# A change to a kernel

A Trainium2 kernel in Tile. Each change is traced through the code before it is run; then its result is given, and at the end why.

## The inputs

From the reference program:

~~~python
D_MODEL = 1024
BATCH = 1
SEQ = 512
DEPTH = 1
H_A = 8
DQK_A = D_MODEL // 16
DV_A = D_MODEL // 8
QK_A = H_A * DQK_A
V_A = H_A * DV_A
CHUNK = 64
CONV_K = 4
H_B = 8
HD_B = D_MODEL // 8
W_B = H_B * HD_B
QBLK = 128
D_FF = 4 * D_MODEL
EPS = 1e-6
IN_SIZES = (QK_A, QK_A, V_A, V_A, H_A, H_A, W_B, W_B, W_B, D_MODEL, D_MODEL)
IN_COLS = sum(IN_SIZES)
N_MIXERS = 2
RMS_EPS = 1e-6
GN_EPS = 1e-6
NEG_INF = -1e30
NSA_HEADS = 16
NSA_HEAD_DIM = 64
NSA_KV_GROUPS = 4
NSA_Q_PER_GROUP = NSA_HEADS // NSA_KV_GROUPS
NSA_WIDTH = NSA_HEADS * NSA_HEAD_DIM
NSA_KV_WIDTH = NSA_KV_GROUPS * NSA_HEAD_DIM
CMP_BLOCK = 32
CMP_STRIDE = 16
CMP_HIDDEN = 256
SLC_BLOCK = 64
SLC_TOPN = 16
SLC_Q_BLOCK = 32
WIN_SIZE = 512
WIN_Q_BLOCK = 128
FORCED_SCORE = 1e3
NSA_PROJ = NSA_WIDTH + 6 * NSA_KV_WIDTH + 3 * NSA_HEADS + 3 * NSA_WIDTH
REL_BUCKETS = 32
REL_MAX_DIST = 128
RET_HEADS = 4
RET_QK_DIM = 256
RET_V_DIM = 512
RET_QK_WIDTH = RET_HEADS * RET_QK_DIM
RET_CHUNK = 128
def setup_inputs(seed=0):
    out = dict(first_inputs(seed))
    for name, value in second_inputs(seed + 1).items():
        if name != "x":
            out[name + "_2"] = value
    return out
def setup_inputs(seed=0):
    import zlib
    import numpy as np
    out = dict(_drawn_inputs(seed))
    spreads = {}
    factors = {'b_gate': 8.0, 'sb_q_norm_g': 3.121, 'sb_k_norm_g': 2.911, 'nsa_cmp_k_pos_2': 2.681}
    for name, (base, spread) in spreads.items():
        noise = np.random.default_rng([zlib.crc32(name.encode()), seed]).standard_normal(out[name].shape)
        drawn = base * np.exp(spread * noise) if base else spread * noise
        out[name] = __import__('jax').numpy.asarray(drawn.astype(out[name].dtype))
    for name, factor in factors.items():
        out[name] = (out[name] * factor).astype(out[name].dtype)
    return out
~~~

## The kernel

This version passes the check below. Parts that the changes do not touch are left out, as marked.

~~~python
from contextlib import ExitStack
import numpy as np
import concourse.bass as bass
import concourse.tile as tile
from concourse import mybir
from concourse._compat import with_exitstack
F32 = mybir.dt.float32
F32R = mybir.dt.float32r
AF = mybir.ActivationFunctionType
OP = mybir.AluOpType
AX = mybir.AxisListType
PSUM = bass.MemoryType.PSUM
T = 512
D = 1024
KT = 8
EPS = 1e-6
NEG = -1e30
LOOKAHEAD = 3
FILL = 2100.0
LAG = 2
TAIL = 2
ZB = 5
MLAG = 2
COOL = 4
WARM = 12
SH = 2
FH = 2
POOL_FROM = 142
QB = 16
ENTER = 6
DLY = 3
NUMS = 3
LATE = 2
P_GMIX, P_GMLP, P_GPRE, P_GML, P_BGA, P_BGB = 0, 8, 16, 24, 32, 40
P_CONV, P_SBQ, P_SBK, P_BIF, P_POSK, P_POSV = 48, 80, 81, 82, 83, 115
NPRM = 147
C_ID, C_OH, C_OHC, C_MASKC, C_MASKR, C_VALID = 0, 128, 512, 1024, 1040, 1424
NCST = 1425
WIDTH = {"u": 544, "h": 512, "v": 560}
# ... lines 40 to 47 left out
    def pair(j):
        return [("p", "w_in", q_b + 256 * j, k_b + 256 * j, k) for k in range(4)]
    def gates(m):
        return [("t", "w_in", c + 128 * m) for c in (o_a, g_a, g_b)]
# ... lines 52 to 66 left out
    def keys(g):
        return [("k", "nsa_w_in", k_s + 64 * g, k_w + 64 * g)]
    def queries(half):
        return [("t", "nsa_w_in", 512 * half + 128 * m) for m in range(4)]
    def zs(p):
        return [("t", "nsa_w_in", z0 + 1024 * b + 128 * p) for b in ((1, 2, 0) if p % 2 == 0 and p else (0, 1, 2))]
# ... lines 73 to 114 left out
    def bucket(dist):
        n = np.maximum(dist, 0)
        nf = np.maximum(n, 1).astype(np.float32)
        large = 16 + (np.log(nf / np.float32(16)) / np.float32(np.log(8.0)) * np.float32(16)).astype(np.int32)
        return np.where(n < 16, n, np.minimum(large, 31))
# ... lines 120 to 131 left out
class Weights:
    def __init__(self, nc, pool, src):
        self.nc, self.pool, self.src = nc, pool, src
        self.width = [WIDTH.get(e[0], 1024) for e in weight_plan()]
        self.n = src.shape[0]
        self.loaded = 0
        self.used = 0
        self.ready = []
    def _load(self):
        nc = self.nc
        n = self.width[self.loaded]
        raw = self.pool.tile([128, 1024], F32, name="wr", tag="wr", bufs=3)[:, 0:n]
        nc.sync.dma_start(raw, self.src[self.loaded][:, 0:n])
        hi = self.pool.tile([128, 1024], F32R, name="wh", tag="wh", bufs=4)[:, 0:n]
        lo = self.pool.tile([128, 1024], F32R, name="wl", tag="wl", bufs=4)[:, 0:n]
        nc.scalar.copy(hi, raw)
        eng = nc.gpsimd if self.loaded >= POOL_FROM else nc.vector
        eng.tensor_tensor(lo, raw, hi.bitcast(F32), OP.subtract)
        self.ready.append((hi, lo))
        self.loaded += 1
    def ahead(self, n=LOOKAHEAD):
        while self.loaded < min(self.used + n, self.n):
            self._load()
    def next(self, ahead=LOOKAHEAD + 1):
        self.ahead(ahead)
        self.used += 1
        return self.ready.pop(0)
class Filler:
    def __init__(self):
        self.work = []
        self.debt = 0.0
        self.left = 0.0
        self.jobs = []
        self.blocked = False
        self.ticks = 0
    def add(self, gen, cost):
        self.work.append(gen)
        self.left += cost
        return gen
    def _step(self):
        try:
            ns = next(self.work[0])
        except StopIteration:
            self.work.pop(0)
            return True
        self.blocked = ns is None
        if ns is None:
            return False
        self.debt -= ns
        self.left -= ns
        return True
    def soon(self, ready, job):
        self.jobs.append((ready, job))
    def _job(self, force=False):
        for i, (ready, job) in enumerate(self.jobs):
            if ready():
                self.jobs.pop(i)
                ns = job()
                self.debt -= ns
                return True
        return False
    def run(self, ns):
        self.debt += ns
        self.ticks += 1
        self._job()
        while self.debt > 0 and self.work:
            if not self._step():
                self.debt = 0.0
        if not self.work:
            self.debt = 0.0
    def finish(self, gen=None):
        while self.work and (gen is None or gen in self.work):
            if not self._step():
                self.ticks += 4
                assert self._job()
        while gen is None and self.jobs:
            self.ticks += 2
            assert self._job()
        self.debt = min(self.debt, 0.0)
def emit(gen):
    for _ in gen:
        pass
@with_exitstack
def tile_blocks(ctx, tc, x, xt, wts, prm, cst, table, post_g, w2k, w2v, out):
    nc = tc.nc
    v, s, g, pe, sy = nc.vector, nc.scalar, nc.gpsimd, nc.tensor, nc.sync
    glob = ctx.enter_context(tc.tile_pool(name="glob", bufs=1))
    dram = ctx.enter_context(tc.tile_pool(name="dram", bufs=1, space=bass.MemoryType.DRAM))
    W = Weights(nc, glob, wts)
    banks = ctx.enter_context(tc.tile_pool(name="banks", bufs=1, space=PSUM))
    def ring(*ids):
        turn = [0]
        def take():
            i = ids[turn[0] % len(ids)]
            turn[0] += 1
            return banks.tile([128, T], F32, name=f"b{i}", tag=f"b{i}", bufs=1)
        return take
    pr = glob.tile([128, NPRM], F32, name="pr")
    sy.dma_start(pr, prm)
    ident = glob.tile([128, 128], F32, name="ident")
    ones = glob.tile([128, 128], F32, name="ones")
    v.memset(ones, 1.0)
    warm = glob.tile([128, 128], F32, name="warm", tag="dg", bufs=2)
    s.activation(warm, ones, AF.Identity, scale=ones[:, 0:1])
# ... lines 236 to 238 left out
    mhalf = glob.tile([128, 32], F32, name="mhalf")
    v.memset(mhalf, -0.5)
    def col(base, k, rows=128):
        return pr[0:rows, base + k:base + k + 1]
    def small(shape, name, bufs=2):
        return glob.tile(shape, F32, name=name, tag=name, bufs=bufs)
    def ts(out_, in_, s1, s2=None, op0=OP.mult, op1=None, eng=None):
        if s2 is None:
            (eng or v).tensor_scalar(out_, in_, s1, None, op0)
        else:
            (eng or v).tensor_scalar(out_, in_, s1, s2, op0, op1)
    def stt(out_, a, sc, b, op0, op1):
        v.scalar_tensor_tensor(out_, a, sc, b, op0, op1)
    def tt(out_, a, b, op=OP.mult, eng=None):
        (eng or v).tensor_tensor(out_, a, b, op)
    def hi_lo(hi, lo, src, hi_in=None, scale=None):
        if scale is None:
            s.copy(hi, src)
            tt(lo, src, hi.bitcast(F32), OP.subtract)
        else:
            s.activation(hi, src, AF.Identity, scale=scale)
            stt(lo, src, scale, hi.bitcast(F32), OP.mult, OP.subtract)
    def rsqrt_mean(ssq, n, name, cols):
        m = small([128, cols], name + "m")
        ts(m, ssq, 1.0 / n, EPS, OP.mult, OP.add)
        r = small([128, cols], name + "r")
        tt(r, m, mhalf[:, 0:cols], OP.pow, eng=g)
        return r
    def row_broadcast(psum, r, name, scale=None):
        ps = psum()
        for tb in range(4):
            dg = glob.tile([128, 128], F32, name="dg", tag="dg", bufs=2)
            ts(dg, ident, r[:, tb:tb + 1])
            pe.matmul(ps[:, 128 * tb:128 * tb + 128], ones, dg, start=True, stop=True)
        o = glob.tile([128, T], F32, name=name, tag="rb", bufs=1)
        s.copy(o, ps)
        return o
    def act_tiles(kt):
        h = glob.tile([128, T], F32R, name=f"ah{kt}", tag="ah", bufs=8)
        l = glob.tile([128, T], F32R, name=f"al{kt}", tag="al", bufs=8)
        return h, l
    def gen_t(psum, acts, evac, w=None, m=128):
        wh, wl = w if w is not None else W.next()
        ps = psum()
# ... lines 283 to 293 left out
        yield 650.0
    def proj_t(psum, acts, w=None, m=128):
        got = []
        emit(gen_t(psum, acts, got.append, w, m))
        return got[0]
# ... lines 299 to 301 left out
        held = []
# ... lines 303 to 324 left out
    def proj_n(psum, acts, tail=1):
        got = {}
        emit(gen_n(psum, acts, got.__setitem__, tail))
        return [got[tb] for tb in range(4)]
    def transposed_acts(psum, src, gain):
        acts = []
        for kt in range(KT):
            ps = psum()
            for tb in range(4):
                pe.transpose(ps[:, 128 * tb:128 * tb + 128], src[:, tb, 128 * kt:128 * kt + 128], ident)
            h, l = act_tiles(kt)
            hi_lo(h, l, ps, scale=col(gain, kt))
            acts.append((h, l))
        return acts
    def first_mixer():
        with tc.tile_pool(name="pa", bufs=1) as pa:
            pj, sc, mx, tp, av = ring(0, 1, 2, 3), ring(4), ring(5), ring(6), ring(7)
            acts = []
            for kt in range(KT):
                xk = pa.tile([128, T], F32, name="xk", tag="w2", bufs=2)
# ... lines 345 to 353 left out
            xn = glob.tile([128, 4, D], F32, name="xn", tag="xbig")
# ... lines 355 to 358 left out
            ha = glob.tile([128, 8, T], F32, name="ha", tag="xbig")
            with tc.tile_pool(name="pm", bufs=1) as pm:
                VA = pm.tile([128, 4, 8, 130], F32, name="VA")
                v.memset(VA[:, :, :, 128:129], 1.0)
                gt = pm.tile([128, 4, 40], F32, name="gt")
                v.memset(gt, 0.0)
                def values(h0, n, w):
                    def evac(tb, ps):
                        s.activation(VA[:, tb, h0:h0 + n, 0:128],
                                     ps[:, 0:128 * n].rearrange("p (a b) -> p a b", a=n), AF.Identity,
                                     scale=rs[:, tb:tb + 1])
                        if w > 128 * n:
                            s.activation(gt[:, tb, :].rearrange("p (a b) -> p a b", b=8)[:, 0:5:4, :],
                                         ps[:, 128 * n:128 * n + 16].rearrange("p (a b) -> p a b", a=2),
                                         AF.Identity, scale=rs[:, tb:tb + 1])
                    emit(gen_n(pj, acts, evac, w=w))
# ... lines 375 to 380 left out
                gi = pa.tile([40, T], F32, name="gi", tag="w2", bufs=2)
                ts(gi, ps[0:40, :], col(P_BIF, 0, 40), op0=OP.add)
                with tc.issue_after(first.ins):
                    R = row_broadcast(mx, rs, "rbc")
                fa = pa.tile([8, T], F32, name="fa", tag="w2", bufs=2)
# ... lines 386 to 388 left out
                lf = pa.tile([8, T], F32, name="lf", tag="w2b", bufs=2)
                ts(lf, gi[32:40, :], 0.0, op0=OP.min)
                tt(lf, lf, fa, OP.subtract)
                F = pa.tile([8, T], F32, name="F", tag="w2b", bufs=2)
                v.tensor_tensor_scan(F, lf, lf, 0.0, OP.add, OP.bypass)
                um = pa.tile([40, T], F32, name="um", tag="ke", bufs=2)
                v.memset(um, 0.0)
                tt(um[0:8, :], gi[0:8, :], F, OP.subtract)
                M = pa.tile([8, T], F32, name="M", tag="w2b", bufs=2)
                v.tensor_tensor_scan(M, um[0:8, :], um[0:8, :], 0.0, OP.max, OP.bypass)
                stt(um[32:40, :], F, -1.0, M, OP.mult, OP.subtract)
                mst = pa.tile([40, T], F32R, name="mst", tag="be", bufs=2)
# ... lines 401 to 403 left out
                s8 = pa.tile([40, 8], F32R, name="s8")
# ... lines 405 to 409 left out
                un = pa.tile([128, 4, 40], F32, name="un")
                v.tensor_copy(un, pst[:, 0:160].rearrange("p (a b) -> p a b", a=4))
                enm = pa.tile([128, 4, 8], F32, name="enm")
                s.activation(enm, un[:, :, 32:40], AF.Exp)
                late = []
                spare = pa.tile([128, 4096], F32, name="spare", tag="VB", bufs=1)
                pj3, sc2 = ring(0, 1, 2), ring(4, 3)
                def flip_head(h, num):
                    pst = tp()
                    for tb in range(4):
                        pe.transpose(pst[:, 128 * tb:128 * tb + 128], num[:, tb, 0:128], ident)
                    s.activation(ha[:, h, :], pst, AF.Identity, scale=col(P_GML, h))
                for j in range(4):
                    qk = []
                    for i in range(2):
                        ps = proj_t(pj3, acts)
                        xp = pm.tile([128, T + 4], F32, name="xp", tag="xp", bufs=2)
                        v.memset(xp[:, 0:3], 0.0)
                        tt(xp[:, 3:T + 3], ps, R)
                        y = pm.tile([128, T], F32, name="y", tag="cv", bufs=2)
# ... lines 430 to 438 left out
                    for e in range(2):
# ... lines 440 to 442 left out
                        if e == 0:
                            qs, kh, kl = (pm.tile([128, T], F32R, name="st", tag=f"st{i}", bufs=1) for i in range(3))
                        else:
                            st = pa.tile([128, 4, T], F32R, name="AT", tag="AT", bufs=1)
# ... lines 447 to 454 left out
                        PT = []
                        for sb in range(4):
                            n = T - 128 * sb
                            E = pm.tile([128, n], F32, name="E", tag=f"E{sb}", bufs=2)
# ... lines 459 to 461 left out
                            S = sc2()
# ... lines 463 to 481 left out
                        jk = glob.tile([128, 128], F32, name="jk", tag="dg", bufs=2)
# ... lines 483 to 498 left out
            with tc.tile_pool(name="py", bufs=1) as py:
                VB = pa.tile([128, 4, D], F32, name="VB", tag="VB", bufs=1)
                def load_values():
                    for c in range(2):
                        ps = proj_n(pj, acts)
                        for tb in range(4):
                            s.activation(VB[:, tb, 512 * c:512 * c + 512], ps[tb], AF.Identity,
                                         scale=rs[:, tb:tb + 1])
# ... lines 507 to 513 left out
                def pair(j):
                    ps = proj_n(pj, acts)
                    Q = pa.tile([128, 4, T], F32, name="Q", tag="Q", bufs=1)
                    ss = small([128, 4, 4], "ssp")
                    for tb in range(4):
                        s.activation(Q[:, tb, :], ps[tb], AF.Identity, scale=rs[:, tb:tb + 1])
                        q2 = pa.tile([128, T], F32, name="q2", tag="w2", bufs=2)
# ... lines 521 to 530 left out
                def pair_heads(j, Q):
                    for e in range(2):
                        QK = []
                        for i, gain in ((0, gqs), (1, col(P_SBK, 0))):
                            pst = mx3()
                            for tb in range(4):
                                pe.transpose(pst[:, 128 * tb:128 * tb + 128],
                                             Q[:, tb, 256 * i + 128 * e:256 * i + 128 * e + 128], ident)
                            hl = [pa.tile([128, T], F32R, name="qkt", tag=f"qkt{i}{a}", bufs=1) for a in range(2)]
                            hi_lo(*hl, pst, scale=gain)
                            QK.append(hl)
                        heads(2 * j + e, *QK)
                def heads(h, qt, kt_):
                    AT = pa.tile([128, 4, T], F32, name="AT", tag="AT", bufs=1)
                    for tb in range(4):
# ... lines 546 to 550 left out
                        be = pa.tile([128, T], F32, name="be", tag="be", bufs=2)
                        ke = pa.tile([128, T], F32, name="ke", tag="ke", bufs=2)
# ... lines 553 to 558 left out
                        inc = pa.tile([128, T + 1], F32, name="inc", tag="inc", bufs=2)
# ... lines 560 to 572 left out
                    ob[h] = pa.tile([128, T], F32, name="ob", tag="ob", bufs=3)
                    s.copy(ob[h], o)
                ys = [None] * 8
                def gates(m):
                    t3 = []
                    for i in range(3):
                        ps = proj_t(pj, acts)
                        o = py.tile([128, T], F32, name="gt", tag=f"gt{i}", bufs=1)
# ... lines 581 to 591 left out
                    yh = py.tile([128, T], F32R, name="yh", tag="yh", bufs=8)
                    yl = py.tile([128, T], F32R, name="yl", tag="yl", bufs=8)
                    hi_lo(yh, yl, so)
                    ys[m] = (yh, yl)
                Q = pair(0)
                load_values()
                pair_heads(0, Q)
                Q = pair(1)
                gates(0)
                pair_heads(1, Q)
                for j in (2, 3):
                    Q = pair(j)
# ... lines 604 to 608 left out
                xbig = glob.tile([128, 4, D], F32, name="xbig", tag="xbig")
# ... lines 610 to 616 left out
    bt_d = dram.tile([16, 128, 384], F32, name="bt_d")
    x2_d = dram.tile([128, 4, D], F32, name="x2_d")
    cb_d = dram.tile([128, 4, 16, 32], F32, name="cb_d")
    def bias_loads(pb):
        tb_ = pb.tile([32, 16], F32, name="tb_")
        sy.dma_start(tb_, table)
        t31 = pb.tile([32, 16], F32, name="t31")
        sy.dma_start(t31, table[31:32, :].to_broadcast([32, 16]))
        oh = pb.tile([32, 384], F32, name="oh")
        sy.dma_start(oh, cst[0:32, C_OH:C_OH + 384])
        mr = pb.tile([16, 384], F32, name="mr")
        sy.dma_start(mr, cst[0:16, C_MASKR:C_MASKR + 384])
        ohc = pb.tile([128, 512], F32, name="ohc")
        sy.dma_start(ohc, cst[:, C_OHC:C_OHC + 512])
        mc = pb.tile([128, 16], F32, name="mc")
        sy.dma_start(mc, cst[:, C_MASKC:C_MASKC + 16])
        tt(tb_, t31, tb_, OP.subtract)
        bd = pb.tile([128, 4, 16], F32, name="bd")
# ... lines 635 to 638 left out
    def bias_tables(psum, pb, tb_, oh, mr, ohc, mc, bd):
        ps = psum()
        pe.matmul(ps[0:16, 0:384], tb_, oh, start=True, stop=True)
        tr = pb.tile([16, 384], F32, name="tr")
# ... lines 643 to 647 left out
        near = pb.tile([128, 16, 16], F32, name="near")
        tt(near, ps[:, 0:256].rearrange("p (k h) -> p h k", h=16),
           mc[:, None, :].to_broadcast([128, 16, 16]), OP.add)
        cb = pb.tile([128, 4, 16, 32], F32, name="cb")
        v.memset(cb, -NEG)
        for tb in range(4):
# ... lines 654 to 661 left out
    def mlp(x1):
        with tc.tile_pool(name="ml", bufs=1) as ml, tc.tile_pool(name="pb", bufs=1) as pb:
# ... lines 664 to 668 left out
            for tb in range(4):
                jk = glob.tile([128, D], F32, name="jk2", tag="wr", bufs=3)
# ... lines 671 to 674 left out
            for f in range(2):
                hid = []
                for m in range(16):
# ... lines 678 to 680 left out
                    a = ml.tile([128, T], F32, name="a", tag="ra", bufs=2)
                    s.activation(a, ps, AF.Relu)
                    a2 = ml.tile([128, T], F32, name="a2", tag="ra2", bufs=2)
                    s.activation(a2, a, AF.Square)
                    h = ml.tile([128, T], F32R, name="hh", tag="hh", bufs=18)
                    l = ml.tile([128, T], F32R, name="hl", tag="hl", bufs=18)
                    hi_lo(h, l, a2)
                    hid.append((h, l))
                for c in range(2):
                    ps = proj_n(pj, hid, 1 + 3 * f * c)
                    for tb in range(4):
                        xs = x1[:, tb, 512 * c:512 * c + 512]
                        stt(xs, ps[tb], r2[:, tb:tb + 1], xs, OP.mult, OP.add)
                        if f == 1:
                            sy.dma_start(x2_d[:, tb, 512 * c:512 * c + 512], xs)
                            jk = glob.tile([128, T], F32, name="jk4", tag="rb", bufs=1)
                            s.activation(jk, xs, AF.Square, accum_out=ssq2[:, c, tb:tb + 1])
        return ssq2
    def nsa(x2, ssq2):
        pn = ctx.enter_context(tc.tile_pool(name="pn", bufs=1))
        valid = glob.tile([128, 1], F32, name="valid")
        sy.dma_start(valid, cst[:, C_VALID:C_VALID + 1])
        kst, qst = {}, {}
        with ExitStack() as pts:
            pt = pts.enter_context(tc.tile_pool(name="pt", bufs=1))
            bank, sc, tp, av = ring(0, 1, 7), ring(2, 3), ring(4, 5), ring(6)
            opened, when, used = [0], [0], [0]
            def pj():
                opened[0] += 1
                when[0] = fill.ticks
                return bank()
            mx = bank
            acts = [act_tiles(kt) for kt in range(KT)]
            def enter(hf):
# ... lines 715 to 718 left out
                for i in range(2):
                    xs = x2[:, 2 * hf + i, :]
                    ts(xs, xs, r[:, i:i + 1])
                for kp in range(4):
                    ps = (sc, tp)[kp % 2]()
                    for kt in (2 * kp, 2 * kp + 1):
                        o = ps[:, 256 * (kt % 2):256 * (kt % 2) + 256]
                        for i in range(2):
                            pe.transpose(o[:, 128 * i:128 * i + 128],
                                         x2[:, 2 * hf + i, 128 * kt:128 * kt + 128], ident)
                    for kt in (2 * kp, 2 * kp + 1):
                        o = ps[:, 256 * (kt % 2):256 * (kt % 2) + 256]
                        h, l = acts[kt]
                        cs = slice(256 * hf, 256 * hf + 256)
                        hi_lo(h[:, cs], l[:, cs], o, scale=col(P_GPRE, kt))
            def half_step(ps, w, hf, kt):
                cs = slice(256 * hf, 256 * hf + 256)
                ah, al = acts[kt]
                a = w[0][:, 128 * kt:128 * kt + 128]
                b = w[1][:, 128 * kt:128 * kt + 128]
                for i, (l_, r_) in enumerate(((a, ah), (a, al), (b, ah))):
                    pe.matmul(ps[:, cs], l_, r_[:, cs], start=(kt + i == 0),
                              stop=(kt == KT - 1 and i == 2), skip_group_check=True)
            vcb = pn.tile([128, 4, 2, 128], F32, name="vcb")
            kc = pn.tile([128, 4, 2, 32], F32R, name="kc")
            gn = pn.tile([128, 4, 48], F32, name="gn")
            vst = pn.tile([128, 4, 8, 128], F32R, name="vst")
            den = pn.tile([128, 4, 16], F32, name="den")
            ptall = glob.tile([128, 2, 2, 4, 256], F32R, name="ptall", tag="xbig")
            turn = [0]
            fill = Filler()
            def tmp(name="w"):
                return pt.tile([128, T], F32, name=name, tag="w", bufs=2)
            def keys_evac(gq):
                def evac(ps):
                    ks = tmp("ks")
                    s.copy(ks, ps)
                    for br in range(2):
                        kh = pn.tile([128, T], F32R, name="kh", tag="kh", bufs=4)
                        kl = pn.tile([128, T], F32R, name="kl", tag="kl", bufs=4)
                        src = ks[64 * br:64 * br + 64, :]
                        same = slice(64 * br, 64 * br + 64)
                        for d_ in range(2):
                            s.copy(kh[64 * d_:64 * d_ + 64, :], src)
                        for d_ in range(2):
                            tt(kl[64 * d_:64 * d_ + 64, :], src, kh[same, :].bitcast(F32), OP.subtract)
                        kst[gq, br] = (kh, kl)
                return evac
            def keys(gq):
                return gen_t(pj, acts, keys_evac(gq))
            def queries_evac(m):
                def evac(ps):
                    for e in range(2):
                        q = pn.tile([128, T], F32R, name="q", tag="qy", bufs=QB)
                        a = slice(64 * e, 64 * e + 64)
                        b = slice(64 - 64 * e, 128 - 64 * e)
                        s.activation(q[a, :], ps[a, :], AF.Copy, scale=-0.125)
                        stt(q[b, :], ps[a, :], -0.125, q[a, :].bitcast(F32), OP.mult, OP.subtract)
                        qst[2 * m + e] = q
                return evac
            def queries(m):
                return gen_t(pj, acts, queries_evac(m))
            def values(br):
                def evac(tb, ps):
                    src = ps[:, 0:256].rearrange("p (g d) -> p g d", g=4)
                    hi = vst[:, tb, 4 * br:4 * br + 4, 0:64]
                    gs = gn[:, tb, 24 * br:24 * br + 24]
                    s.activation(gs, ps[:, 256:280], AF.Tanh, scale=0.5)
                    ts(gs, gs, 0.25, 0.25, OP.mult, OP.add)
                    s.copy(hi, src)
                    tt(vst[:, tb, 4 * br:4 * br + 4, 64:128], src, hi.bitcast(F32), OP.subtract)
                emit(gen_n((ring(3, 4, 5, 6), ring(2, 0, 1, 7))[br], acts, evac, w=280))
                if br == 0:
                    ts(gn[:, 0, 0:16], gn[:, 0, 0:16], valid)
            def compress(i, hooks=((), ())):
                src = []
                def evac(ps):
                    t_ = tmp("kv")
                    s.copy(t_, ps)
                    src.append(t_)
                for m in range(2):
                    yield from weave(gen_t(pj, acts, evac), hooks[m])
                w2 = pt.tile([128, 2, 128 if i == 0 else 64], F32, name="w2", tag="pct", bufs=1)
# ... lines 802 to 804 left out
                def block(j1, j2):
                    F_ = pt.tile([128, 4, 4, 32], F32, name="F_", tag="z", bufs=ZB)
# ... lines 807 to 815 left out
                    Fh = pn.tile([128, 4, 128], F32R, name="Fh", tag="qy", bufs=QB)
                    Fl = pn.tile([128, 4, 128], F32R, name="Fl", tag="qy", bufs=QB)
# ... lines 818 to 826 left out
            def cmp_hidden(Fs, st):
# ... lines 828 to 840 left out
                th = pt.tile([128, 256], F32, name="th", tag="z", bufs=ZB)
# ... lines 842 to 845 left out
            def cmp_middle(th):
                pst = mx()
                for k in range(2):
                    pe.transpose(pst[:, 128 * k:128 * k + 128], th[:, 128 * k:128 * k + 128], ident)
                hT = pt.tile([128, 256], F32, name="hT", tag="z", bufs=ZB)
                ts(hT, pst[:, 0:256], 0.5)
                return hT
            pct = {}
            def cmp_output(i, hT, w2):
# ... lines 855 to 864 left out
                else:
                    vc = glob.tile([128, 128], F32, name="vc", tag="dg", bufs=2)[:, 0:64]
# ... lines 867 to 869 left out
            def spread_values(gq):
                vc = pct["v"]
                for r in range(4):
                    o = vcb[32 * r:32 * r + 32, gq, r // 2, 64 * (r % 2):64 * (r % 2) + 64]
                    (s.copy, v.tensor_copy)[r % 2](o, vc[32 * gq:32 * gq + 32, :])
            def project(p, br):
                if (p, br) in zt:
                    return
                while live[0] == ZB:
                    yield None
                live[0] += 1
                z = pt.tile([128, T], F32, name="z", tag="z", bufs=ZB)
                def evac(ps):
                    s.activation(z, ps, AF.Tanh, scale=0.5)
                    stt(z, z, 1.0, ps, OP.add, OP.mult)
                yield from gen_t(pj, acts, evac)
                zt[p, br] = z
            zt = {}
            live = [0]
            def weave(gen, hooks):
                for k, ns in enumerate(gen):
                    yield ns
                    if k in hooks:
                        hooks[k]()
            def early():
                st = {}
                def middle():
                    st["hT"] = cmp_middle(st["th"])
                def output(i):
                    cmp_output(i, st["hT"], st[i])
                Fs, st[0] = yield from compress(0)
                yield from both(cmp_hidden(Fs, st), queries(4))
                Fs, st[1] = yield from compress(1, ({2: middle}, {2: lambda: output(0)}))
                yield from both(cmp_hidden(Fs, st), queries(5))
                yield from weave(project(0, 2), {3: middle})
                attend(0)
                yield from weave(keys(2), {1: lambda: output(1), 3: lambda: spread_values(0), 5: lambda: spread_values(1)})
            def both(a, b):
                for k, ns in enumerate(b):
                    yield ns
                    if k % 2 == 1:
                        try:
                            yield next(a)
                        except StopIteration:
                            pass
                yield from a
            sums = {}
            def load_near(gq):
                P = glob.tile([128, 16, 32], F32, name="Pc", tag="rb", bufs=1)
                sy.dma_start(P.rearrange("p (t r) c -> p t r c", t=4), cb_d[:, :, 4 * gq:4 * gq + 4, :])
                pct["p", gq] = P
            def cmp_scores(gq, half):
                P = pct["p", gq]
                S = mx()
                used[0] = opened[0]
                for i in range(2):
                    for r in range(4):
                        t0 = 256 * half + 128 * i
                        pe.matmul(S[:, 256 * i + 64 * r:256 * i + 64 * r + 64], qst[4 * gq + r][:, t0:t0 + 128],
                                  kc[:, gq].rearrange("p a b -> p (a b)"), start=True, stop=True)
                S4 = S.rearrange("p (a l b) -> p a l b", l=2, b=32)
                Ph = P[:, 8 * half:8 * half + 8, :]
                for l in range(2):
                    tt(Ph, S4[:, :, l, :], Ph, OP.add)
            def cmp_shift(gq):
                P = pct["p", gq]
                mns = small([128, 16], "mns")
                v.tensor_reduce(mns, P, AX.X, OP.min)
                tt(P, P, mns[:, :, None].to_broadcast([128, 16, 32]), OP.subtract)
            def cmp_exp(gq):
                P = pct["p", gq]
                s.activation(P, P, AF.Exp, scale=-1.0)
                v.reduce_sum(den[:, :, 4 * gq:4 * gq + 4], P.rearrange("p (t r) c -> p t r c", t=4), AX.X)
            def cmp_gate(gq):
                P = pct["p", gq]
                r = small([128, 4, 4], "rgc")
                h4 = slice(4 * gq, 4 * gq + 4)
                v.reciprocal(r, den[:, :, h4])
                tt(r, r, gn[:, :, h4])
                tt(P, P, r.rearrange("p t r -> p (t r)")[:, :, None].to_broadcast([128, 16, 32]))
            def cmp_flip(gq):
                P = pct["p", gq]
                pst = mx()
                for tb in range(4):
                    pe.transpose(pst[:, 128 * tb:128 * tb + 128],
                                 P[:, 4 * tb:4 * tb + 4, :].rearrange("p r c -> p (r c)"), ident)
                o = pt.tile([128, T], F32, name="pct", tag="pct", bufs=1)
                s.copy(o, pst)
                pct["t", gq] = o
            ys = [None] * 8
            done = {}
            def finish(p):
                used[0] = opened[0]
                rb = mx()
                pe.matmul(rb, vcb[:, p // 2, p % 2, :], pct[p], start=True, stop=True)
                z = zt[p, 0]
                tt(z, z, rb)
                merge(p, z)
                return 860.0
            def merge(p, z):
                part = sums.setdefault(p, [])
                part.append(z)
                if len(part) > 1:
                    tt(part[0], part[0], z, OP.add, eng=g)
                    live[0] -= 1
                if len(part) == 3:
                    t0 = fill.ticks
                    fill.soon(lambda: fill.ticks >= t0 + DLY, lambda: split(p, part[0]))
            latest = [None]
            def split(p, y):
                yh = pn.tile([128, T], F32R, name="yh", tag="qy", bufs=QB)
                yl = pn.tile([128, T], F32R, name="yl", tag="qy", bufs=QB)
                with tc.issue_after(latest[0].ins):
                    hi_lo(yh, yl, y)
                ys[p] = (yh, yl)
                live[0] -= 1
                return 0.0
            def free():
                return opened[0] > used[0] and fill.ticks >= when[0] + COOL or fill.blocked or not fill.work
            def attend(p):
                for br in (1, 2):
                    if p in done and (p, br) in zt and (p, br) not in joined:
                        joined.add((p, br))
                        z = zt[p, br]
                        tt(z, z, done[p][br - 1], eng=g)
                        merge(p, z)
            joined = set()
            def attended(p, ots):
                done[p] = ots
                attend(p)
            def combine(p):
                def flip(gq):
                    used[0] = opened[0]
                    cmp_flip(gq)
                    pct[2 * gq] = pct[2 * gq + 1] = pct.pop(("t", gq))
                    fill.soon(free, lambda: finish(2 * gq))
                    if gq < 3:
                        load_near(gq + 1)
                def score(gq, half):
                    return {SH: lambda: cmp_scores(gq, half)}
                def shift(gq):
                    return {0: lambda: cmp_shift(gq), 2: lambda: cmp_exp(gq), 4: lambda: cmp_gate(gq)}
                gq = p // 2
                if p == 1:
                    spread = {4: lambda: spread_values(2), 6: lambda: spread_values(3)}
                    order = ((0, {**score(0, 0), **spread}), (1, score(0, 1)), (2, shift(0)))
                elif p == 2:
                    order = ((1, {FH: lambda: flip(0)}), (2, score(1, 0)), (0, score(1, 1)))
                elif p == 3:
                    order = ((0, shift(1)), (1, {FH: lambda: flip(1)}), (2, {}))
                elif p % 2:
                    order = ((0, {FH: lambda: flip(gq)}), (1, {}), (2, {}))
                else:
                    order = ((1, score(gq, 0)), (2, score(gq, 1)), (0, shift(gq)))
                for br, hooks in order:
                    yield from weave(project(p, br), hooks)
                    attend(p)
                    if br == 0 and p % 2:
                        fill.soon(lambda: free() and p in pct, lambda: finish(p))
            class Unit:
                def __init__(self, h, br, bt, t1):
                    self.h, self.br, self.bt, self.t1 = h, br, bt, t1
                    self.P = {}
                    self.PT = {}
                def scores(self, tb):
                    h, br = self.h, self.br
                    kh, kl = kst[h // 4, br]
                    n = 128 * tb + 128
                    S = sc()
                    q = qst[h][:, 128 * tb:128 * tb + 128]
                    pe.matmul(S[:, 0:n], q, kh[:, 0:n], start=True, stop=False)
                    pe.matmul(S[:, 0:n], q, kl[:, 0:n], start=False, stop=True)
                    nm = small([128, 1], "nm", 4)
                    v.tensor_tensor_reduce(S[:, 0:n], S[:, 0:n], self.bt[:, h % 2, 512 - n:512], 1.0,
                                           -NEG, OP.add, OP.min, nm)
                    P = pt.tile([128, n], F32, name="P", tag=f"P{tb}", bufs=1)
                    rd = small([128, 1], "rd", 4)
                    latest[0] = s.activation(P[:, 0:n], S[:, 0:n], AF.Exp, bias=nm, scale=-1.0, accum_out=rd)
                    v.reciprocal(rd, rd)
                    ts(P[:, 0:n], P[:, 0:n], rd, gn[:, tb, 16 * br + 16 + h:16 * br + 17 + h], OP.mult, OP.mult)
                    self.P[tb] = P
                def flip(self, tb):
                    n = 128 * tb + 128
                    half, i = divmod(tb, 2)
                    if i == 0:
                        self.PT[half] = (ptall[:, turn[0], 0], ptall[:, turn[0], 1])
                        turn[0] = 1 - turn[0]
                    PTh, PTl = self.PT[half]
                    P = self.P.pop(tb)
                    pst = tp()
                    for sb in range(tb + 1):
                        pe.transpose(pst[:, 128 * sb:128 * sb + 128], P[:, 128 * sb:128 * sb + 128], ident)
                    src = pst[:, 0:n].rearrange("p (a b) -> p a b", b=128)
                    hi = PTh[:, 0:tb + 1, 128 * i:128 * i + 128]
                    s.copy(hi, src)
                    tt(PTl[:, 0:tb + 1, 128 * i:128 * i + 128], src, hi.bitcast(F32), OP.subtract)
                def mix(self, half):
                    if half == 0:
# ... lines 1068 to 1072 left out
                    for part, P_ in enumerate((PTh, PTl)):
                        for sb in range(nsb):
                            lo = 128 if sb == nsb - 1 else 0
                            pe.matmul(o[:, c0 + lo:c0 + 256], vst[:, sb, 4 * self.br + self.h // 4, :],
                                      P_[:, sb, lo:256], start=(part + sb == 0),
                                      stop=(part == 1 and sb == nsb - 1), skip_group_check=True)
                    if half == 1:
                        a = slice(0, 64) if self.h % 2 == 0 else slice(64, 128)
# ... lines 1081 to 1083 left out
            def attention(fill):
# ... lines 1085 to 1095 left out
                def mixes(limit=MLAG):
                    if len(pend_mix) > 0 and (tick[0] >= pend_mix[0][2] + limit):
                        u, half, _ = pend_mix.pop(0)
                        u.mix(half)
                        if u.h % 2 == 1 and u.br == 1 and half == 1:
                            attended(u.h // 2, u.ots)
                def flips(limit):
                    if len(pend_flip) > limit:
                        u, tb = pend_flip.pop(0)
                        u.flip(tb)
                        if tb % 2 == 1:
                            return [(u, tb // 2, tick[0])]
                    return []
                bts = []
                bt2 = [pt.tile([128, 2, 512], F32, name="bt", tag=f"bt{i}", bufs=1) for i in range(2)]
                for bt in bt2:
                    v.memset(bt[:, :, 0:256], 0.0)
                def load_bias(p):
                    bt = bt2[p % 2]
                    base = bt_d[2 * p:2 * p + 2]
                    sy.dma_start(bt[:, :, 256:512], bass.AP(tensor=base.tensor, offset=base.offset + 127,
                                                            ap=[[383, 128], [128 * 384, 2], [1, 256]]))
                    bts.append(bt)
                load_bias(0)
                for p in range(8):
                    while p >= 2 and not {(p - 2, 1), (p - 2, 2)} <= joined:
                        fill.ticks += 1
                        assert fill._job() or fill._step() or fill.ticks < 9999
                    while (p // 2, 1) not in kst or 2 * p + 1 not in qst:
                        assert fill._step()
                    bt = bts.pop(0)
                    ots = []
                    for br in range(2):
                        t1 = pt.tile([128, T], F32, name="t1", tag="ot", bufs=4)
                        ots.append(t1)
                        for e in range(2):
                            u = Unit(2 * p + e, br, bt, t1)
                            u.ots = ots
                            for tb in range(4):
                                steps -= 1
                                tick[0] += 1
                                ns = FILL if p < 2 else fill.left / (steps + TAIL)
                                u.scores(tb)
                                fill.run(ns / 2)
                                new = flips(LAG)
                                fill.run(ns / 2)
                                mixes()
                                pend_mix += new
                                pend_flip.append((u, tb))
                            if br == 0 and e == 1 and p < 7:
                                load_bias(p + 1)
                while pend_flip or pend_mix:
                    tick[0] += 1
                    new = flips(0)
                    fill.run(ns)
                    mixes()
                    pend_mix += new
# ... lines 1153 to 1170 left out
            load_near(0)
            fill.add(early(), 50200.0)
            attention(fill)
            fill.finish()
        with tc.tile_pool(name="pf", bufs=1) as pf:
            pj = ring(*range(8))
            gb_ = pf.tile([128, D], F32, name="gb_")
            sy.dma_start(gb_, post_g.to_broadcast([128, D]))
            ssq = pf.tile([128, 2, 4], F32, name="ssq2")
            yg = pf.tile([128, 4, D], F32, name="yg")
            means = []
            xr = glob.tile([128, 4, D], F32, name="xr", tag="xbig")
            sy.dma_start(xr, x2_d)
            for c in range(2):
                ps = proj_n(pj, ys, 1 + 2 * c)
                for tb in range(4):
                    cs = slice(512 * c, 512 * c + 512)
                    jk = glob.tile([128, T], F32, name="jk3", tag="wr", bufs=3)
                    s.activation(jk, ps[tb], AF.Square, accum_out=ssq[:, c, tb:tb + 1])
                    m = pf.tile([128, 1], F32, name="m", tag=f"m{c}{tb}")
# ... lines 1191 to 1208 left out
ARGS = ["x", "xt", "wts", "prm", "cst", "table", "post_g", "w2k", "w2v"]
def host_arrays(x, norm_mix_g, w_in, b_if, b_gate, conv_w, mlstm_norm_g, sb_q_norm_g, sb_k_norm_g, w_out,
# ... lines 1211 to 1213 left out
    A = lambda a: np.asarray(a)
# ... lines 1215 to 1220 left out
    def cols(a, k):
        return A(a).reshape(k, 128).T
# ... lines 1223 to 1242 left out
def kernel(**inputs):
    from concourse import bacc as _bacc
    from concourse.bass_utils import run_bass_kernel_spmd as _run
    arrays = host_arrays(**inputs)
    nc = _bacc.Bacc("TRN2", target_bir_lowering=False, num_devices=1)
    aps = [nc.dram_tensor(f"in_{n}_dram", arrays[n].shape, mybir.dt.from_np(arrays[n].dtype),
                          kind="ExternalInput").ap() for n in ARGS]
    out = nc.dram_tensor("out_0_dram", (T, D), F32, kind="ExternalOutput").ap()
    with tile.TileContext(nc) as tc:
        tile_blocks(tc, *aps, out)
    r = _run(nc, [{f"in_{n}_dram": arrays[n] for n in ARGS}], core_ids=[0])
    return np.asarray(r.results[0]["out_0_dram"]).reshape(1, T, D)
~~~

## The check

Each version is built for the chip and then run in the instruction-level simulator with its race detector on. The run must end, and the outputs must be finite and agree with the reference within bounds. A version can fail by a data race, a semaphore race, a deadlock, NaN or inf, wrong values, a read of memory that it has not written, or a refusal by the build. The simulator fills memory that was never written with NaN and refuses most reads of bytes that still belong to an earlier tile. Tile gives a tile its slot at its first write; tiles of one tag take their slots in the order in which the code first writes them, while other ready work may be reordered; a deadlock over slots is found when the kernel is built. The race detector takes semaphore waits and drains, with what follows from them, as order. Queue order serves between TensorE's matmuls and transposes, except in the row-tile case below; on another engine it does not order a compute instruction's write after an earlier compute instruction's read, whatever the distance. It also counts as data races, when nothing orders them, two engines on one PSUM bank and 32-partition quadrant, reads included; two matmuls from different row tiles of one tiling mode into one bank and quadrant; and two Pool instructions in which different Q7 cores both read or both write the same 16 partitions, the cores being counted from each operand's start partition. A wait on an engine's compute instruction covers its earlier compute instructions. Most reads of SBUF or PSUM bytes last written under another tensor's name are refused, padding included.

## Change 1, to the kernel above

~~~diff
--- before.py
+++ after.py
@@ -745,6 +745,13 @@
             vst = pn.tile([128, 4, 8, 128], F32R, name="vst")
             den = pn.tile([128, 4, 16], F32, name="den")
             ptall = glob.tile([128, 2, 2, 4, 256], F32R, name="ptall", tag="xbig")
+            gz = pn.tile([128, 152], F32R, name="gz")
+            v.memset(gz.bitcast(F32), 0.0)
+            gsel = pn.tile([128, 2, 128], F32R, name="gsel")
+            for b in range(2):
+                tt(gsel[:, b, :].rearrange("p (e d) -> p e d", e=2),
+                   ident[:, 2 * b:2 * b + 2, None].to_broadcast([128, 2, 64]),
+                   ident[:, 4 + 2 * b:6 + 2 * b, None].to_broadcast([128, 2, 64]), OP.add)
             turn = [0]
             fill = Filler()
             def tmp(name="w"):
@@ -904,6 +911,7 @@
                 yield from weave(project(0, 2), {3: middle})
                 attend(0)
                 yield from weave(keys(2), {1: lambda: output(1), 3: lambda: spread_values(0), 5: lambda: spread_values(1)})
+                started[0] = True
             def both(a, b):
                 for k, ns in enumerate(b):
                     yield ns
@@ -986,9 +994,43 @@
                 return 0.0
             def free():
                 return opened[0] > used[0] and fill.ticks >= when[0] + COOL or fill.blocked or not fill.work
+            def gate_rows(p, dn):
+                gs = small([128, 4, 2, 2], "gs")
+                v.reciprocal(gs, dn)
+                tt(gs, gs, gn[:, :, 16:48].rearrange("p t (b h) -> p t b h", b=2)[:, :, :, 2 * p:2 * p + 2])
+                g4 = gs.rearrange("p t b e -> p t (b e)")
+                gh = gz[:, 0:32].rearrange("p (t c) -> p t c", c=8)
+                v.tensor_copy(gh[:, :, 0:4], g4)
+                tt(gh[:, :, 4:8], g4, gh[:, :, 0:4].bitcast(F32), OP.subtract)
+                t0 = fill.ticks
+                fill.soon(lambda: fill.ticks >= t0 + 2, lambda: gate_flip(p))
+                return 0.0
+            def gate_flip(p):
+                pst = tp()
+                for tb in range(4):
+                    pe.transpose(pst[:, 128 * tb:128 * tb + 128], gz[:, 8 * tb:8 * tb + 128].bitcast(F32), ident)
+                o = pt.tile([128, T], F32R, name="gT", tag="w", bufs=2)
+                s.copy(o, pst)
+                t0 = fill.ticks
+                for br in (1, 2):
+                    fill.soon(lambda br=br: fill.ticks >= t0 + 2 and (p, br) in zt, lambda br=br: gate_scale(p, br, o))
+                return 450.0
+            def gate_scale(p, br, o):
+                rb = tp()
+                pe.matmul(rb, gsel[:, br - 1, :], o, start=True, stop=True)
+                z = zt[p, br]
+                tt(z, z, rb)
+                scaled.add((p, br))
+                if {(p, 1), (p, 2)} <= scaled:
+                    gated.add(p)
+                attend(p)
+                return 230.0
+            scaled = set()
+            gated = {-1}
+            started = [False]
             def attend(p):
                 for br in (1, 2):
-                    if p in done and (p, br) in zt and (p, br) not in joined:
+                    if p in done and (p, br) in scaled and (p, br) not in joined:
                         joined.add((p, br))
                         z = zt[p, br]
                         tt(z, z, done[p][br - 1], eng=g)
@@ -1027,8 +1069,8 @@
                     if br == 0 and p % 2:
                         fill.soon(lambda: free() and p in pct, lambda: finish(p))
             class Unit:
-                def __init__(self, h, br, bt, t1):
-                    self.h, self.br, self.bt, self.t1 = h, br, bt, t1
+                def __init__(self, h, br, bt, t1, dn):
+                    self.h, self.br, self.bt, self.t1, self.dn = h, br, bt, t1, dn
                     self.P = {}
                     self.PT = {}
                 def scores(self, tb):
@@ -1043,10 +1085,8 @@
                     v.tensor_tensor_reduce(S[:, 0:n], S[:, 0:n], self.bt[:, h % 2, 512 - n:512], 1.0,
                                            -NEG, OP.add, OP.min, nm)
                     P = pt.tile([128, n], F32, name="P", tag=f"P{tb}", bufs=1)
-                    rd = small([128, 1], "rd", 4)
-                    latest[0] = s.activation(P[:, 0:n], S[:, 0:n], AF.Exp, bias=nm, scale=-1.0, accum_out=rd)
-                    v.reciprocal(rd, rd)
-                    ts(P[:, 0:n], P[:, 0:n], rd, gn[:, tb, 16 * br + 16 + h:16 * br + 17 + h], OP.mult, OP.mult)
+                    latest[0] = s.activation(P[:, 0:n], S[:, 0:n], AF.Exp, bias=nm, scale=-1.0,
+                                             accum_out=self.dn[:, tb, br, h % 2:h % 2 + 1])
                     self.P[tb] = P
                 def flip(self, tb):
                     n = 128 * tb + 128
@@ -1125,11 +1165,12 @@
                         assert fill._step()
                     bt = bts.pop(0)
                     ots = []
+                    dn = small([128, 4, 2, 2], "dn")
                     for br in range(2):
                         t1 = pt.tile([128, T], F32, name="t1", tag="ot", bufs=4)
                         ots.append(t1)
                         for e in range(2):
-                            u = Unit(2 * p + e, br, bt, t1)
+                            u = Unit(2 * p + e, br, bt, t1, dn)
                             u.ots = ots
                             for tb in range(4):
                                 steps -= 1
@@ -1144,6 +1185,7 @@
                                 pend_flip.append((u, tb))
                             if br == 0 and e == 1 and p < 7:
                                 load_bias(p + 1)
+                    fill.soon(lambda p=p, dn=dn: p - 1 in gated and started[0], lambda p=p, dn=dn: gate_rows(p, dn))
                 while pend_flip or pend_mix:
                     tick[0] += 1
                     new = flips(0)
~~~

### Trace

1. The hunks in order.
 - Hunk 1: new pn tiles `gz` [128,152] F32R (608 B) and `gsel` [128,2,128] F32R (1024 B), filled by VectorE from `ident`.
 - Hunk 2: `started[0] = True` at the end of `early`.
 - Hunk 3: `gate_rows`, `gate_flip`, `gate_scale`; tags "gs" (2 bufs) and "w" (2 bufs, shared with `tmp`); PSUM ring `tp` (banks 4, 5); `attend` now tests `scaled` instead of `zt`.
 - Hunk 4: `Unit` takes `dn`.
 - Hunk 5: `scores` drops the reciprocal and the scaling of `P`; `accum_out` goes to `dn[:, tb, br, h % 2]`.
 - Hunks 6 and 7: `dn` per pair (tag "dn", 2 bufs), and a `fill.soon` job for `gate_rows`.

2. Selector values. For b=0 the two operands are `ident[:, 0:2]` and `ident[:, 4:6]`; for b=1 they are `ident[:, 2:4]` and `ident[:, 6:8]`. So gsel[k,b,e,d] is 1 at k = 2b+e and k = 4+2b+e, and 0 elsewhere. Both inputs start at partition 0, so the Vector rule on start quadrants is kept. `ident` is already used by `enter`'s transposes. The values 0 and 1 are exact in F32R.

3. Contents of `gz`. `v.memset(gz.bitcast(F32), 0.0)` writes all 152 columns. Then `gh[:, :, 0:4]` takes the rounded gate, at column 8t+c with c = 2·br+e, and `gh[:, :, 4:8]` the remainder, at column 8t+4+c. `gate_flip` reads columns 8·tb to 8·tb+127: tb=0 gives 0..127, tb=1 gives 8..135, tb=3 gives 24..151, and the width is 152. Row k<8 of the transpose is the wanted column. Rows 8 and up hold later blocks or zeros, which are finite and meet zero weights. Every read byte has been written.

4. Gate indices. The old scalar was `gn[:, tb, 16 * br + 16 + h]`. The new one is `gn[:, :, 16:48]` split as b=2, h=16 and cut at 2p:2p+2, which is 16+16·br+2p+e: the same column. `dn[:, tb, br, e]` has 4·2·2 = 16 entries, and the loop over br, e, tb writes each once. The job is registered after the br loop, so the reciprocal is recorded after all sixteen writers.

5. Is moving the normalisation past the mix sound? Each output column of `mix` belongs to one query, so a factor per query and head commutes with the sum. `gate_scale` computes rb[64e+d, query] = hi+lo of that factor, and z is laid out with head 2p on partitions 0–63 and 2p+1 on 64–127, as the `a` slices in `mix` show for t1. The exponent is shifted by the row's extremum, so P ≤ 1 and its sum is at least 1; no overflow and no zero divisor. The middle lines of `mix` are left out, but nothing printed in it depends on P being normalised.

6. Can z be scaled twice, or after it was merged? `attend` needs `(p, br) in scaled`, and `gate_scale` adds that only after `tt(z, z, rb)`. Its two jobs have distinct br. An accumulator `part[0]` is therefore already scaled before any add. If `done` comes later, `attended` calls `attend` again; if `done` comes first, `gate_scale` calls it. The loss of effect of `attend(0)` inside `early` is covered.

7. Reuse of `gz`, "gs" and "dn". `gate_rows(p)` waits for `p - 1 in gated`, and p-1 enters `gated` only after its flip and both scales, so one pair at a time uses `gz`. The initial `{-1}` admits p=0. For `dn` with two slots, the first write at p=2 waits for dn(0)'s reader, which is recorded by then: the loop `not {(p - 2, 1), (p - 2, 2)} <= joined` runs before p starts, and joined implies scaled, hence `gate_rows(p-2)` was emitted. The same holds at p=7 for p=5.

8. Tag "w". `o` in `gate_flip` holds one of two slots until its two matmuls. `compress` keeps two `kv` tiles per call, which together with `o` would be three. Does that meet? `started[0]` is set only after `early`, which contains both `compress` calls, so `gate_rows(0)` cannot precede them. Afterwards `keys` takes one `ks` at a time, which fits the other slot, and only one `o` is live.

9. PSUM. `tp` is banks 4 and 5, shared with `flip`. Each use writes the bank by TensorE and evacuates it in the same function: `s.copy(o, pst)`, or `tt(z, z, rb)` on VectorE with one PSUM input. The Trainium skill's PSUM page allows at most one PSUM tensor input for a Vector instruction, and z is in SBUF. Tile orders engines per bank, and no bank is held across jobs. The matmul has K=128, M=128, N=512: one bank, `start=True`. The four transposes fill disjoint 128-column parts and accumulate nothing.

10. Can the waits for `joined` lock? At p=2 the printed budget is 32 steps of 2100, or 67200, against 50200 for `early`, and the loop also calls `_step`. Ticks rise by 1 each trip, so the +2 conditions mature. `project` blocks at `live[0] == ZB` = 5, perhaps three z of one pair and two of the next, so the older pair likely has what its scales need. No cycle appears.

11. The end of the filler. After p=7 three flips remain, so the tail takes about five trips, each one tick. If undisturbed, `gate_rows(7)` runs at t+1, `gate_flip` at t+3, and the first `gate_scale` at t+5. `finish` then adds 2 ticks per job and asserts `_job()`. The scale jobs need 2 ticks, which matches. A lone `split` needs DLY=3, so would `assert self._job()` fail? It would if a single `split` were newly queued and nothing else was ready. The printed lines do not fix this: `finish(6)`, `finish(7)` or an earlier split can stand beside it, and lines 1153 to 1170 are left out. In the old order `attended(7)` in the last trip, or a late `finish(7)`, already had the same shape. This remains a risk but is not shown.

12. Space, in bytes. Printed glob: weights 45056, ah/al 32768, xbig 16384, rb 2048, dg 1024, ident and ones 1024, pr 588, mhalf 128 = 99020, plus roughly 1300 of small tiles with the new dn and gs. pn: 71680 + 1632 new = 73312. pt: w 4096, pct 2048, z 10240, P 5120, bt 8192, ot 8192 = 37888. The sum is about 211500 against about 208 KiB. The SBUF page of the Trainium skill gives about 208 KiB usable. It fits by some 1.4 KB, short of unseen small tiles; `rd` gives back its four slots.

13. Removed waits. The old `ts` on P stood between Exp and `flip`; now the transpose reads P straight from ScalarE, and Tile tracks that read. `latest[0]` still holds the Exp, so `issue_after` has its instruction.

14. Weighing. Dataflow, indices and slot order close. The riskiest new access is the reuse of `gz` and `dn` across pairs, closed by `p - 1 in gated` and by the `joined` loop. The residual doubts are the final assertion and the thin SBUF margin, neither established by the printed lines. The forecast is that the version passes.

Verdict before the run: it passes the check (chance of passing: 66 in 100).

### Result

The version passed the check. It also gave the right result on a Trainium2 chip.

## Why change 1 passed

A near version deadlocked:

~~~text
DeadlockException: Deadlock detected!
Tile Pc_9121 (needed by I-9122, InstDMACopy from kernel.py::926) is waiting for a slot of tag 'rb' of pool 'glob' (bufs=1); all of that tag's slots are held by Pc_7564.
Tile xr_11571 (needed by I-11572, InstDMACopy from kernel.py::1219) is waiting for a slot of tag 'xbig' of pool 'glob' (bufs=1); all of that tag's slots are held by ptall_6879.
Tile kv_8180 (needed by I-8181, InstTensorCopy from kernel.py::804) is waiting for a slot of tag 'w' of pool 'pt' (bufs=2); all of that tag's slots are held by gT_8155, kv_8083.
[cut]
~~~

From that version to this one:

~~~diff
--- before.py
+++ after.py
@@ -912,4 +912,5 @@
                 attend(0)
                 yield from weave(keys(2), {1: lambda: output(1), 3: lambda: spread_values(0), 5: lambda: spread_values(1)})
+                started[0] = True
             def both(a, b):
                 for k, ns in enumerate(b):
@@ -1004,4 +1005,5 @@
                 t0 = fill.ticks
                 fill.soon(lambda: fill.ticks >= t0 + 2, lambda: gate_flip(p))
+                return 0.0
             def gate_flip(p):
                 pst = tp()
@@ -1020,7 +1022,11 @@
                 tt(z, z, rb)
                 scaled.add((p, br))
+                if {(p, 1), (p, 2)} <= scaled:
+                    gated.add(p)
                 attend(p)
                 return 230.0
             scaled = set()
+            gated = {-1}
+            started = [False]
             def attend(p):
                 for br in (1, 2):
@@ -1180,5 +1186,5 @@
                             if br == 0 and e == 1 and p < 7:
                                 load_bias(p + 1)
-                    gate_rows(p, dn)
+                    fill.soon(lambda p=p, dn=dn: p - 1 in gated and started[0], lambda p=p, dn=dn: gate_rows(p, dn))
                 while pend_flip or pend_mix:
                     tick[0] += 1
~~~

The weak place is tag "w" of pool `pt`, with two slots shared by `tmp` and the new `gT` tile. Each `compress` call appends two `kv` tiles to `src`, so it needs both slots at once.

`gT` is released only after both `gate_scale` matmuls. These wait for `(p, br) in zt`, and the last z of pair 0 that `early` projects, `project(0, 2)`, comes after both `compress` calls.

The near version called `gate_rows(p, dn)` directly when pair p ended, so a `gT` could be written between two `kv` tiles. Its message shows that state: `kv_8180` waits for a slot while `gT_8155` and `kv_8083` hold both. Likely the release of `gT` needs a z that comes behind the stuck `kv` work, which closes the cycle. The waits of `Pc` and `xr` are likely consequences.

Here `fill.soon(lambda p=p, dn=dn: p - 1 in gated and started[0], ...)` holds the job back, and `started[0] = True` stands at the end of `early`, after both `compress` calls. `gated` gains p only when both branches are scaled, so one `gT` is live at a time and the other slot serves `ks`.

The deciding rule is that tiles of one tag take slots in the order of their first writes. It comes from the stated check; the full slots come from the message.

The trace in hindsight. Step 8 decided it: it counted two `kv` tiles plus `o` as three against two slots and closed this with `started[0]` and the one-`o` limit, which is what the near version's deadlock confirms. No step that bears on the verdict is false; step 1 slips in having `gz` filled from `ident`, for `gz` is zeroed by a memset, as step 3 says, and only `gsel` comes from `ident`. Step 14 put `gz` and `dn` foremost, while the place seen to break is tag "w". Step 10's split of five z tiles into three and two was a guess. Step 11 left the final `assert self._job()` open, partly over left-out lines, and step 12 left a margin of about 1.4 KB; the pass settles both for this build. Step 5 rested on the left-out lines of `mix`, and the right values in the simulator and on the chip settle that too.

To carry over. When a deferred job takes a slot of a small tag shared with a generator that holds several tiles at once, check that the job cannot start until the generator is past them, and that its tile's last reader is not queued behind that generator.
